# A change to a kernel

A Trainium2 kernel in raw Bass. Each change is traced through the code before it is run; then its result is given, and at the end why.

## The inputs

From the reference program:

~~~python
D_MODEL = 1024
BATCH = 1
SEQ = 512
DEPTH = 1
A_WIDTH = 256
A_GROUPS = 4
A_GDIM = A_WIDTH // A_GROUPS
CHUNK = 128
B_WIDTH = 256
POOL_WINDOWS = (2, 4, 8, 16)
B_GROUPS = len(POOL_WINDOWS)
B_GDIM = B_WIDTH // B_GROUPS
C_HEADS = 4
C_HEAD_DIM = 64
C_VDIM = 2 * C_HEAD_DIM
C_QK_WIDTH = C_HEADS * 2 * C_HEAD_DIM
C_V_WIDTH = C_HEADS * C_VDIM
Q_BLOCK = 128
N_BUCKETS = 32
MAX_EXACT = 16
MAX_DISTANCE = 128
IN_COLS = 2 * A_WIDTH + B_WIDTH + 2 * C_QK_WIDTH + C_V_WIDTH
N_BRANCH = 3
D_FF = 2816
CONV_WIDTH = 3
EPS = 1e-6
MEM_LEN = 256
A_HEADS = 8
A_HEAD_DIM = 64
A_WIDTH_2 = A_HEADS * A_HEAD_DIM
MOBA_BLOCK = 256
MOBA_TOPK = 3
G_HEADS = 4
G_WIDTH = D_MODEL - A_WIDTH_2
G_HEAD_V = G_WIDTH // G_HEADS
G_KEY_WIDTH = G_WIDTH // 2
G_HEAD_K = G_KEY_WIDTH // G_HEADS
G_GATE_RANK = 16
G_GATE_NORM = 16.0
G_CHUNK = 64
MIX_WIDTH = A_WIDTH_2 + G_WIDTH
IN_SPLITS = (A_WIDTH_2, A_WIDTH_2, A_WIDTH_2, G_KEY_WIDTH, G_KEY_WIDTH, G_WIDTH, G_GATE_RANK, G_WIDTH)
X_HEADS = 4
def setup_inputs(seed=0):
    out = dict(first_inputs(seed))
    for name, value in second_inputs(seed + 1).items():
        if name != "x":
            out[name + "_2"] = value
    return out
def setup_inputs(seed=0):
    import zlib
    import numpy as np
    out = dict(_drawn_inputs(seed))
    spreads = {}
    factors = {'b_gate': 8.0,
     'sgu_ln_g': 3.821,
     'sgu_ln_b': 8.0,
     'sgu_b': 2.968,
     'diff_lam': 6.582,
     'conv_b': 8.0,
     'b_gate_2': 2.76,
     'g_norm_2': 3.052,
     'norm_xattn_2': 8.0,
     'norm_mem_2': 7.251,
     'norm_mlp_2': 5.9}
    for name, (base, spread) in spreads.items():
        noise = np.random.default_rng([zlib.crc32(name.encode()), seed]).standard_normal(out[name].shape)
        drawn = base * np.exp(spread * noise) if base else spread * noise
        out[name] = jnp.asarray(drawn.astype(out[name].dtype))
    for name, factor in factors.items():
        out[name] = (out[name] * factor).astype(out[name].dtype)
    return out
~~~

## The kernel

This version passes the check below. Parts that the changes do not touch are left out, as marked.

~~~python
import math
import numpy as np
import concourse.bass as bass
from concourse import mybir
F32 = mybir.dt.float32
F32R = mybir.dt.float32r
U32 = mybir.dt.uint32
ALU = mybir.AluOpType
ACT = mybir.ActivationFunctionType
AX_X = mybir.AxisListType.X
P = 128
D = 1024
KT = D // P
T = 512
# ... lines 15 to 33 left out
M = 256
MT = M // P
# ... lines 36 to 77 left out
        self.mark(ins)
        self.wait()
def pairs_offset(qb):
    return P * (qb * (qb + 1) // 2)
SCORES = pairs_offset(TT)
def turned_offset(kb):
    return P * (kb * TT - kb * (kb - 1) // 2)
class Names:
    pass
def semaphores(nc):
    s = Names()
    def named(names):
        return [nc.alloc_semaphore(name) for name in names.split()]
    (s.panel_done, s.lo_ready, s.hi_ready, s.evac) = named(
        "panel_done lo_ready hi_ready evac")
    (s.steps, s.vec_in, s.consts_in, s.early_in) = named(
        "steps vec_in consts_in early_in")
    (s.line_in, s.lines_out, s.lines_set, s.line_done) = named(
        "line_in lines_out lines_set line_done")
    (s.line_copied, s.x_hi, s.x_squared, s.h_ready) = named(
        "line_copied x_hi x_squared h_ready")
    (s.sums, s.col_done, s.mean_ready, s.pow_done) = named(
        "sums col_done mean_ready pow_done")
    (s.rs_ready, s.row_done, s.row_ready, s.u_ready) = named(
        "rs_ready row_done row_ready u_ready")
    (s.va_gelu, s.ln_mean, s.ln_pow, s.v_normed) = named(
        "va_gelu ln_mean ln_pow v_normed")
    (s.ws_masked, s.spatial_done, s.pooled, s.poolmm_done) = named(
        "ws_masked spatial_done pooled poolmm_done")
    (s.lam_dots, s.lam_exps, s.v_done, s.qk_hi) = named(
        "lam_dots lam_exps v_done qk_hi")
    (s.qk_ready, s.v_hi, s.v_ready, s.bias_in) = named(
        "qk_ready v_hi v_ready bias_in")
    (s.score_done, s.scored, s.negated, s.exped) = named(
        "score_done scored negated exped")
    (s.blended, s.turned, s.turned_hi, s.turned_ready) = named(
        "blended turned turned_hi turned_ready")
    (s.pv_done, s.o_evac, s.gated, s.o_squared) = named(
        "pv_done o_evac gated o_squared")
    (s.ocol_done, s.omean_ready, s.opow_done) = named(
        "ocol_done omean_ready opow_done")
    (s.orow_done, s.o_normed, s.yc_hi, s.yc_ready) = named(
        "orow_done o_normed yc_hi yc_ready")
    (s.yab_written, s.yab_hi, s.yab_ready, s.m_summed) = named(
        "yab_written yab_hi yab_ready m_summed")
    (s.m_hi, s.m_ready, s.tapped, s.conved) = named(
        "m_hi m_ready tapped conved")
    (s.gelued, s.acted, s.act_hi, s.act_ready) = named(
        "gelued acted act_hi act_ready")
    (s.out_done, s.x_second, s.sums2, s.act_steps) = named(
        "out_done x_second sums2 act_steps")
    (s.pow_a, s.mean_b, s.rowa_done, s.rowa_ready) = named(
        "pow_a mean_b rowa_done rowa_ready")
    (s.mem_in, s.mem_hi, s.mem_sq, s.mem_sums) = named(
        "mem_in mem_hi mem_sq mem_sums")
    (s.mem_ready, s.mcol_done, s.mmean_ready, s.mpow_done) = named(
        "mem_ready mcol_done mmean_ready mpow_done")
    (s.mrow_done, s.mrow_ready, s.late_in) = named(
        "mrow_done mrow_ready late_in")
    (s.logit_done, s.logit_abs, s.soft_ready, s.b_ready) = named(
        "logit_done logit_abs soft_ready b_ready")
    (s.b_exped, s.qb_ready, s.kd_shift, s.kd_exped) = named(
        "b_exped qb_ready kd_shift kd_exped")
    (s.kd_ready, s.kd_turned, s.kd_copied, s.last_exped) = named(
        "kd_ready kd_turned kd_copied last_exped")
    (s.updates_done, s.states_ready, s.shifted, s.level_exped) = named(
        "updates_done states_ready shifted level_exped")
    (s.level_ready, s.level_done, s.level_taken, s.og_done) = named(
        "level_ready level_done level_taken og_done")
    (s.og_evac, s.og_squared, s.gcol_done, s.gmean_ready) = named(
        "og_evac og_squared gcol_done gmean_ready")
    (s.gpow_done, s.grow_done, s.og_normed) = named(
        "gpow_done grow_done og_normed")
    (s.y_hi, s.y_ready, s.xq_hi, s.xq_ready) = named(
        "y_hi y_ready xq_hi xq_ready")
    (s.xscore_done, s.xneg) = named(
        "xscore_done xneg")
    (s.xexped, s.xblended, s.xturned, s.xturned_hi) = named(
        "xexped xblended xturned xturned_hi")
    (s.xturned_ready, s.xpv_done, s.ox_hi, s.ox_ready) = named(
        "xturned_ready xpv_done ox_hi ox_ready")
    (s.acted2, s.act2_hi, s.act2_ready, s.final_scaled) = named(
        "acted2 act2_hi act2_ready final_scaled")
    (s.mem_scaled, s.silued) = named(
        "mem_scaled silued")
    s.a_cleared, s.ke_cleared, s.q_scaled, s.qk_product = named("a_cleared ke_cleared q_scaled qk_product")
    (s.xk_hi, s.xk_ready, s.xv_hi, s.xv_ready) = named(
        "xk_hi xk_ready xv_hi xv_ready")
    s.load = named(" ".join(f"load{n}" for n in range(RING)))
    s.x_in = named(" ".join(f"x_in{n}" for n in range(4)))
    return s
def build(nc, dram, out):
    s = semaphores(nc)
    b = place(nc)
    scratch = nc.dram_tensor("bias_lines", (HEADS, P * LINE), F32).ap()
    line_dram = nc.dram_tensor("bias_line", (HEADS, LINE), F32).ap()
    with nc.Block() as block:
        @block.sync
        def _(sp):
            sync_program(nc, sp, s, b, dram, scratch, out)
        @block.scalar
        def _(act):
            scalar_program(nc, act, s, b, dram, scratch, line_dram)
        @block.vector
        def _(dve):
            vector_program(nc, dve, s, b)
        @block.gpsimd
        def _(pool):
            gpsimd_program(nc, pool, s, b)
        @block.tensor
        def _(pe):
            tensor_program(nc, pe, s, b)
KB = 1024
def place(nc):
    b = Names()
    base = (nc.sbuf_base + 31) // 32 * 32
    def at(name, offset, shape, dt=F32):
        return nc.alloc_sbuf_tensor_at(name, [P] + shape, dt, offset=base + int(offset))
    off = [0]
    def nxt(name, shape, dt=F32):
        start = off[0]
        off[0] += (4 * int(np.prod(shape)) + 31) // 32 * 32
        return at(name, start, shape, dt)
    b.x = nxt("x", [KT, T])
    b.hh = nxt("hh", [KT, T], F32R)
    b.hl = nxt("hl", [KT, T], F32R)
    b.stage = nxt("stage", [RING, D])
    b.wh = nxt("wh", [RING, D], F32R)
    b.wl = nxt("wl", [RING, D], F32R)
    b.rrow = nxt("rrow", [T])
    b.sumsq = nxt("sumsq", [T])
    b.tmp = nxt("tmp", [2, T])
    b.diag = nxt("diag", [2, T])
    b.consts = nxt("consts", [2, P])
    b.vec = nxt("vec", [NVEC])
    b.half_bg = nxt("half_bg", [24])
    b.gg = nxt("gg", [8])
    b.small = nxt("small", [96])
    b.mx = nxt("mx", [8])
    b.neg = nxt("neg", [8])
    b.sums = nxt("sums", [8])
    b.rec = nxt("rec", [8])
    b.turn = nxt("turn", [8])
    b.small2 = nxt("small2", [64])
    r0 = off[0]
    R = lambda kb: r0 + kb * KB
    b.qk = at("qk", R(0), [8, T])
    b.v = at("v", R(16), [TT, 512])
    b.qh = at("qh", R(24), [T], F32R)
    b.ql = at("ql", R(26), [T], F32R)
    b.kh = at("kh", R(28), [T], F32R)
    b.kl = at("kl", R(30), [T], F32R)
    b.vh = at("vh", R(32), [TT, P], F32R)
    b.vl = at("vl", R(34), [TT, P], F32R)
    b.s = at("s", R(36), [2, SCORES])
    b.th = at("th", R(46), [SCORES], F32R)
    b.tl = at("tl", R(51), [SCORES], F32R)
    b.ga = at("ga", R(56), [16, T])
    b.yab = at("yab", R(88), [4, T])
    b.o = at("o", R(96), [4, T])
    b.bias = at("bias", R(104), [T])
    b.lines = at("lines", R(24), [LINE])
    b.u = at("u", R(56), [2, T])
    b.va = at("va", R(60), [TT, 256])
    b.early = at("early", R(64), [D])
    b.ws = at("ws", R(68), [4, P])
    b.inv = at("inv", R(70), [2, T])
    b.xb = at("xb", R(74), [2, T + 16])
# ... lines 246 to 266 left out
    b.mem = at("mem", R(60), [KT, M])
# ... lines 268 to 270 left out
    b.memh = at("memh", R(84), [KT, M], F32R)
    b.meml = at("meml", R(92), [KT, M], F32R)
    b.kx = at("kx", R(100), [KT, M])
    b.mrow = at("mrow", R(108), [M])
    b.msum = at("msum", R(109), [M])
# ... lines 276 to 301 left out
    b.kxh = at("kxh", R(8), [2, M], F32R)
    b.kxl = at("kxl", R(10), [2, M], F32R)
    b.vxh = at("vxh", R(12), [MT, 256], F32R)
    b.vxl = at("vxl", R(14), [MT, 256], F32R)
    b.xs = at("xs", R(16), [TT, M])
# ... lines 307 to 318 left out
    b.ps = nc.alloc_psum_tensor("ps", [P, 8, 512], F32)
# ... lines 320 to 362 left out
def sync_program(nc, sp, s, b, dram, scratch, out):
# ... lines 364 to 366 left out
    sp.wait_ge(s.x_in[1], 16)
    sp.dma_start(b.stage[:, 1, :], stream[1]).then_inc(s.load[1], 16)
    sp.wait_ge(s.x_in[2], 16)
    for p in range(2, RING):
        sp.dma_start(b.stage[:, p, :], stream[p]).then_inc(s.load[p], 16)
    sp.wait_ge(s.x_in[3], 16)
# ... lines 373 to 390 left out
def scalar_program(nc, act, s, b, dram, scratch, line_dram):
# ... lines 392 to 396 left out
    for c in range(4):
        act.dma_start(b.x[:, 2 * c:2 * c + 2, :], dram["x"][:, 2 * c:2 * c + 2, :]).then_inc(s.x_in[c], 16)
# ... lines 399 to 405 left out
    def x_parts(k, name, evac, sums=None):
        if sums is not None:
            act.wait_ge(s.sums, sums)
        if evac is not None:
            act.wait_ge(s.evac, evac + 1)
        AR(b.hh[:, k, :], b.x[:, k, :], ACT.Copy, scale=col(b, name, k)).then_inc(s.x_hi, 1)
    def x_square(k, half):
        AR(b.tmp[:, half, :], b.x[:, k, :], ACT.Square).then_inc(s.x_squared, 1)
    def row(n):
        act.wait_ge(s.row_done, n)
        A(b.rrow[:], b.ps[:, 7, :], ACT.Copy).then_inc(s.row_ready, 1)
# ... lines 417 to 420 left out
    for k in range(KT):
        if k % 2 == 0:
            act.wait_ge(s.x_in[k // 2], 16)
        x_parts(k, "attn_norm_g", None)
    hi(Panel(1))
    for k in range(KT):
        if k >= 2:
            act.wait_ge(s.sums, k)
# ... lines 429 to 464 left out
    def exp_pair(qb):
        for c in range(2):
            n = 4 * c + qb
            sc = b.s[:, c, pairs_offset(qb):pairs_offset(qb + 1)]
            A(sc, sc, ACT.Exp, bias=b.neg[:, n:n + 1], accum_out=b.sums[:, n:n + 1]).then_inc(s.exped, 1)
# ... lines 470 to 516 left out
    for i in range(2):
        for u in range(4):
            hi(Panel(P_PROJ + u + RING + RING * i))
            act.wait_ge(s.m_summed, 4 * i + u + 1)
            AR(b.mh[:, 4 * i + u, :], b.tmp[:, 0, :], ACT.Copy, scale=0.5).then_inc(s.m_hi, 1)
    def residual_loop(p0, e0, name, norm):
        act.wait_ge(s.sums, 9 * norm + 1)
        def body(i):
            for u in range(4):
                hi(Panel(p0 + u + RING + RING * i) if isinstance(i, int) else Panel(p0 + u + RING, RING, i))
                x_parts(4 * i + u, name, e0 + 4 * i + u, 9 * norm + 4 * i + u)
                x_square(4 * i + u, u % 2)
        if p0 in (P_XO, P_WOUT):
            body(0)
            body(1)
        else:
            with act.Fori(0, 2) as i:
                body(i)
    residual_loop(P_WOUT, E_WOUT, "ffn_norm_g", 1)
    def up_body(i, first):
        for a in range(2):
            j = 2 * i + a
            hi(Panel(P_UP + 2 * a + RING, RING, i))
            if first and a == 0:
                row(2)
            act.wait_ge(s.evac, E_UP + 4 * i + 2 * a + 1)
            AR(b.cb[:, a, :], b.gb[:, a, 2:], ACT.Identity, bias=col(b, "conv_b", j),
              scale=col(b, "conv2", j)).then_inc(s.tapped, 1)
            act.wait_ge(s.conved, j + 1)
            A(b.cb[:, a, :], b.cb[:, a, :], ACT.Gelu).then_inc(s.gelued, 1)
            hi(Panel(P_UP + 2 * a + 1 + RING, RING, i))
            act.wait_ge(s.acted, j + 1)
            AR(b.ah[:, j, :], b.tmp[:, a, :], ACT.Copy).then_inc(s.act_hi, 1)
    up_body(0, True)
    with act.Fori(1, FT1 // 2) as i:
        up_body(i, False)
    act.wait_ge(s.sums, 19)
    for i in range(2):
        for c in range(4):
            k = 4 * i + c
            for m in range(3):
                hi(Panel(P_DOWN + 12 * i + 3 * c + m + RING))
            act.wait_ge(s.sums, 18 + k)
            act.wait_ge(s.sums2, 1 + k)
            act.wait_ge(s.evac, E_DOWN + k + 1)
            AR(b.hh[:, k, :], b.x[:, k, :], ACT.Copy, scale=b.gg[:, bass.ds(k, 1)]).then_inc(s.x_hi, 1)
            x_square(k, c % 2)
            AR(b.sq2[:, c % 2, :], b.x[:, k, :], ACT.Square,
              scale=col(b, "final_norm_g", k)).then_inc(s.x_second, 1)
    block2_scalar(nc, act, s, b, dram, scratch, A, AR, hi, row, x_parts, x_square, residual_loop, exp_pair)
def bias_tile(scratch, h):
    row = scratch[h, P - 1:P - 1 + (LINE - 1) * P]
    return row.rearrange("(p j) -> p j", p=P)[:, 0:T]
def bias_tiles(scratch, h):
    rows = scratch[bass.ds(h, 2), P - 1:P - 1 + (LINE - 1) * P]
    return rows.rearrange("h (p j) -> p h j", p=P)[:, :, 0:T]
def vector_program(nc, dve, s, b):
    V = nc.vector
    st = Steps(dve, s.steps)
    def bank(e):
        return b.ps[:, e % 4, :]
    def lo(p):
        if isinstance(p.index, int) and p.index >= P_END:
            return
        dve.wait_ge(s.hi_ready, p.index + 1)
        wh, wl = parts_of(b, p)
        V.tensor_tensor(wl, b.stage[:, p.slot, :], f32(wh), ALU.subtract).then_inc(s.lo_ready, 1)
    def evac_row(p, e, dst, slot):
        dve.wait_ge(s.panel_done, p.index + 1)
        V.tensor_tensor(dst, b.ps[:, slot, :], b.rrow[:], ALU.mult).then_inc(s.evac, 1)
    def x_rest(k, name, count):
        dve.wait_ge(s.x_hi, count)
        scale = b.gg[:, bass.ds(k, 1)] if name == "gg" else col(b, name, k)
        V.scalar_tensor_tensor(b.hl[:, k, :], b.x[:, k, :], scale, f32(b.hh[:, k, :]),
                               ALU.mult, ALU.subtract).then_inc(s.h_ready, 1)
    def x_sum(half, count, sums):
        dve.wait_ge(s.x_squared, count)
        dve.wait_ge(s.sums, sums)
        V.tensor_tensor(b.sumsq[:], b.sumsq[:], b.tmp[:, half, :], ALU.add).then_inc(s.sums, 1)
    def mean(n, width=D, eps=1e-6):
        dve.wait_ge(s.col_done, n)
        V.tensor_scalar(b.mean, b.ps[:, 7, 0:4], 1.0 / width, eps, ALU.mult, ALU.add).then_inc(s.mean_ready, 1)
    st.mark(V.memset(b.expo, -0.5))
    V.memset(b.sumsq[:], 0.0).then_inc(s.sums, 1)
    for buf in (b.xb[:, 0, 0:16], b.xb[:, 1, 0:16], b.s1[:, 0:16], b.s2[:, 0:16]):
        st.mark(V.memset(buf, 0.0))
    lo(Panel(0))
    dve.wait_ge(s.vec_in, 16)
    for k in range(KT):
        if k % 2 == 0:
            dve.wait_ge(s.x_in[k // 2], 16)
        x_rest(k, "attn_norm_g", k + 1)
    lo(Panel(1))
    for k in range(KT):
        x_sum(k % 2, k + 1, k + 1)
        if k in (1, 5):
            lo(Panel(2 + k // 4))
    st.mark(V.tensor_scalar(b.half_bg[:], b.vec[:, VEC["b_gate"]:VEC["b_gate"] + 24], 0.5, None, ALU.mult))
    st.mark(V.tensor_scalar(b.subln, col(b, "subln", 0), 1.0 - LAM_INIT, None, ALU.mult))
    st.mark(V.tensor_tensor(b.gg[:], b.vec[:, VEC["final_norm_g"]:VEC["final_norm_g"] + 8],
                            b.vec[:, VEC["norm_mix"]:VEC["norm_mix"] + 8], ALU.mult))
    dve.wait_ge(s.early_in, 64)
    lam = b.early[:, 768:1024].rearrange("p (a c d) -> p a c d", a=2, c=2)
    prod = b.tmp[:, 0, 0:128].rearrange("p (a d) -> p a d", a=2)
    st.link(V.tensor_tensor(prod, lam[:, :, 0, :], lam[:, :, 1, :], ALU.mult))
    V.tensor_reduce(b.lam_d, prod, AX_X, ALU.add).then_inc(s.lam_dots, 1)
    dve.wait_ge(s.consts_in, 16)
    mean(1)
    dve.wait_ge(s.pow_done, 1)
    dve.wait_ge(s.row_ready, 1)
    evac_row(Panel(P_U), E_U, b.u[:, 0, :], 0)
    lo(Panel(P_U + RING))
    evac_row(Panel(P_U + 1), E_U + 1, b.u[:, 1, :], 1)
    lo(Panel(P_U + 1 + RING))
    lo(Panel(P_VA + RING))
    dve.wait_ge(s.panel_done, P_VA + 2)
    for t in range(TT):
        ins = V.tensor_scalar(b.va[:, t, :], b.ps[:, 2 + t // 2, 256 * (t % 2):256 * (t % 2) + 256],
                              b.rs[:, t:t + 1], None, ALU.mult)
        if t % 2:
            ins.then_inc(s.evac, 1)
    lo(Panel(P_VA + 1 + RING))
    evac_row(Panel(P_POOL), E_POOL, b.xb[:, 0, 16:], 0)
    lo(Panel(P_POOL + RING))
    dve.wait_ge(s.va_gelu, 1)
    for t in range(TT):
        st.link(V.bn_stats(b.ln_stats[:, 6 * t:6 * t + 6], b.va[:, t, :]))
        st.link(V.bn_aggr(b.ln_mv[:, 2 * t:2 * t + 2], b.ln_stats[:, 6 * t:6 * t + 6]))
    var = b.ln_mv.rearrange("p (t c) -> p t c", c=2)
    V.tensor_scalar(b.ln_var, var[:, :, 1], 1e-5, None, ALU.add).then_inc(s.ln_mean, 1)
    evac_row(Panel(P_POOL + 1), E_POOL + 1, b.xb[:, 1, 16:], 1)
    lo(Panel(P_POOL + 1 + RING))
    dve.wait_ge(s.ln_pow, 1)
    for t in range(TT):
        st.mark(V.tensor_scalar(b.va[:, t, :], b.va[:, t, :], b.ln_mv[:, 2 * t:2 * t + 1], b.ln_rs[:, t:t + 1],
                                ALU.subtract, ALU.mult))
    st.wait()
    st.link(V.tensor_tensor(b.va[:], b.va[:], b.early[:, 256:512].unsqueeze(1).to_broadcast([P, TT, 256]),
                            ALU.mult))
    V.tensor_tensor(b.va[:], b.va[:], b.early[:, 512:768].unsqueeze(1).to_broadcast([P, TT, 256]),
                    ALU.add).then_inc(s.v_normed, 1)
    def wsum(dst, src, shift, parts):
        st.link(V.tensor_tensor(dst[parts, 16:], src[parts, 16:], src[parts, 16 - shift:16 + T - shift], ALU.add))
    every, high, low = slice(0, P), slice(64, P), slice(0, 64)
    x0, x1 = b.xb[:, 0, :], b.xb[:, 1, :]
    dve.wait_ge(s.evac, E_POOL + 2)
    wsum(b.s1, x0, 1, every)
    wsum(b.s2, b.s1, 2, high)
    for parts, src in ((low, b.s1), (high, b.s2)):
        st.mark(V.tensor_tensor(b.pool[parts, 0, :], src[parts, 16:], b.inv[parts, 0, :], ALU.mult))
    st.wait()
    V.tensor_tensor(b.pool[:, 0, :], b.pool[:, 0, :], x0[:, 16:], ALU.subtract).then_inc(s.pooled, 1)
    wsum(b.s1, x1, 1, every)
    wsum(b.s2, b.s1, 2, every)
    wsum(b.s1, b.s2, 4, every)
    wsum(b.s2, b.s1, 8, high)
    for parts, src in ((low, b.s1), (high, b.s2)):
        st.mark(V.tensor_tensor(b.pool[parts, 1, :], src[parts, 16:], b.inv[parts, 1, :], ALU.mult))
    st.wait()
    V.tensor_tensor(b.pool[:, 1, :], b.pool[:, 1, :], x1[:, 16:], ALU.subtract).then_inc(s.pooled, 1)
    dve.wait_ge(s.lam_exps, 1)
    st.link(V.tensor_tensor(b.nlam, b.lam_e[:, 1:2], b.lam_e[:, 0:1], ALU.subtract))
    st.link(V.tensor_scalar(b.nlam, b.nlam, -LAM_INIT, None, ALU.add))
    with dve.Fori(0, 2) as i:
        for u in range(RING):
            e = E_Q + u
# ... lines 683 to 723 left out
    with dve.Fori(0, 4) as i:
# ... lines 725 to 730 left out
        for u in range(4):
# ... lines 732 to 742 left out
            if u == 1:
                dve.wait_ge(s.exped, 8 * i + 8)
                st.link(V.reciprocal(b.rec[:, 0:4], b.sums[:, 0:4]))
# ... lines 746 to 748 left out
                st.link(V.reciprocal(b.rec[:, 4:8], b.sums[:, 4:8]))
# ... lines 750 to 789 left out
    for i in range(2):
        for u in range(4):
# ... lines 792 to 800 left out
            branch(2, b.gatec[:, j, :], b.sumsq[:])
# ... lines 802 to 804 left out
            V.tensor_tensor(b.tmp[:, 0, :], b.tmp[:, 0, :], b.sumsq[:], ALU.add).then_inc(s.m_summed, 1)
# ... lines 806 to 811 left out
    def residual_loop(p0, e0, name, norm):
        V.memset(b.sumsq[:], 0.0).then_inc(s.sums, 1)
# ... lines 814 to 857 left out
    V.memset(b.sumsq[:], 0.0).then_inc(s.sums, 1)
# ... lines 859 to 875 left out
    block2_vector(nc, dve, s, b, st, lo, evac_row, mean, x_rest, x_sum, residual_loop,
                  score_pair)
def act_rest(nc, dve, s, b, j, half):
    dve.wait_ge(s.act_hi, j + 1)
    dve.wait_ge(s.acted, j + 1)
    nc.vector.tensor_tensor(b.al[:, j, :], b.tmp[:, half, :], f32(b.ah[:, j, :]),
                            ALU.subtract).then_inc(s.act_ready, 1)
def gpsimd_program(nc, pool, s, b):
    G = nc.gpsimd
    G.memset(b.lines[0:HEADS, T:LINE], NEG).then_inc(s.lines_set, 1)
    pool.wait_ge(s.early_in, 64)
    G.affine_select(out=b.ws[:], in_=b.ws[:], compare_op=ALU.is_ge, fill=0.0, base=0,
                    pattern=[[0, 4], [1, P]], channel_multiplier=-1).then_inc(s.ws_masked, 1)
    def power(n):
        pool.wait_ge(s.mean_ready, n)
        G.tensor_tensor(b.rs, b.mean, b.expo[:, 0:4], ALU.pow).then_inc(s.pow_done, 1)
    power(1)
    pool.wait_ge(s.ln_mean, 1)
    G.tensor_tensor(b.ln_rs, b.ln_var, b.expo[:, 0:4], ALU.pow).then_inc(s.ln_pow, 1)
    pool.wait_ge(s.omean_ready, 1)
    G.tensor_tensor(b.ors, b.omean, b.expo, ALU.pow).then_inc(s.opow_done, 1)
    power(2)
    pool.wait_ge(s.mean_ready, 3)
    G.tensor_tensor(b.rsa, b.mean, b.expo[:, 0:4], ALU.pow).then_inc(s.pow_a, 1)
    pool.wait_ge(s.mean_b, 1)
    G.tensor_tensor(b.rs, b.mean, b.expo[:, 0:4], ALU.pow).then_inc(s.pow_done, 1)
    pool.wait_ge(s.mmean_ready, 1)
    G.tensor_tensor(b.mrs, b.mmean, b.expo[:, 0:MT], ALU.pow).then_inc(s.mpow_done, 1)
    pool.wait_ge(s.pv_done, 12)
    pool.wait_ge(s.v_ready, 8)
    pool.wait_ge(s.turned_ready, 48)
    G.memset(b.a[:], 0.0).then_inc(s.a_cleared, 1)
    pool.wait_ge(s.panel_done, P_VG + 4)
    G.memset(b.ke[:], 0.0).then_inc(s.ke_cleared, 1)
    for n in range(2):
        pool.wait_ge(s.gmean_ready, n + 1)
        G.tensor_tensor(b.grs[:, 8 * n:8 * n + 8], b.gmean[:, 8 * n:8 * n + 8], b.expo[:, 0:8],
                        ALU.pow).then_inc(s.gpow_done, 1)
    for n in (4, 5, 6):
        power(n)
def tensor_program(nc, pe, s, b):
    MM = nc.tensor.matmul
    def three(out, wh, wl, xh, xl, start, stop):
        MM(out, wh, xh, start=start, stop=False, skip_group_check=True)
        MM(out, wh, xl, start=False, stop=False, skip_group_check=True)
        return MM(out, wl, xh, start=False, stop=stop, skip_group_check=True)
    def begin(p, e):
        pe.wait_ge(s.lo_ready, p.index + 1)
        if e is not None:
            pe.wait_ge(s.evac, e - 3)
    def w(p, a, n=P):
        wh, wl = parts_of(b, p)
        return wh[:, a:a + n], wl[:, a:a + n]
    def features(p, e, slot, xh=None, xl=None, tiles=range(KT), last=KT, width=T, ready=None, between=None):
        xh, xl = (b.hh, b.hl) if xh is None else (xh, xl)
        begin(p, e)
        for n, k in enumerate(tiles):
            for step in (between or {}).get(n, ()):
                step()
            if ready:
                ready(k)
            wh, wl = w(p, P * n)
            ins = three(b.ps[:, slot, 0:width], wh, wl, xh[:, k, 0:width], xl[:, k, 0:width], k == 0, k == last - 1)
        ins.then_inc(s.panel_done, 1)
    def column_sums(n, sums):
        pe.wait_ge(s.sums, sums)
        if n > 1:
            pe.wait_ge(s.row_ready, n - 1)
        for t in range(TT):
            ins = MM(b.ps[:, 7, t:t + 1], b.sumsq[:, P * t:P * t + P], b.ones[:, 0:1], start=True, stop=True)
        ins.then_inc(s.col_done, 1)
    def spread(out, r, n=TT):
        for t in range(n):
            ins = nc.tensor.transpose(out[:, P * t:P * t + P], r[:, t:t + 1].to_broadcast([P, P]), b.ident)
        return ins
    def row(n):
        if n == 3:
            pe.wait_ge(s.rs_ready, 1)
        else:
            pe.wait_ge(s.pow_done, n)
# ... lines 956 to 961 stand in the diff
        p = Panel(P_VA + m)
        if m == 1:
            pe.wait_ge(s.consts_in, 16)
            column_sums(1, 9)
        begin(p, None)
        for k in range(4 * m, 4 * m + 4):
            if k == 6:
                row(1)
            wh, wl = w(p, 256 * (k - 4 * m), 256)
            for t in range(TT):
                tok = slice(P * t, P * t + P)
                ins = three(b.ps[:, 2 + t // 2, 256 * (t % 2):256 * (t % 2) + 256],
                            b.hh[:, k, tok], b.hl[:, k, tok], wh, wl, k == 0 and t % 2 == 0, k == KT - 1)
        ins.then_inc(s.panel_done, 1)
    for u in range(2):
        features(Panel(P_POOL + u), E_POOL + u, u)
    pe.wait_ge(s.line_in, 32)
    MM(b.ps[0:HEADS, 4, :], b.tables[0:NB, :], b.onehot[0:NB, :], start=True, stop=True).then_inc(s.line_done, 1)
    with pe.Fori(0, 2) as i:
        for u in range(RING):
            features(Panel(P_Q + u, RING, i), E_Q + u + RING * i, (E_Q + u) % 4)
    pe.wait_ge(s.v_normed, 1)
    pe.wait_ge(s.ws_masked, 1)
    pe.wait_ge(s.line_copied, 1)
    for f in range(2):
        for c in range(TT):
            for g in range(2):
                ins = MM(b.ps[64 * g:64 * g + 64, 4 + f, P * c:P * c + P],
                         b.va[:, c, 64 * (2 * f + g):64 * (2 * f + g) + 64], b.ws[:, 2 * f + g, :],
                         start=True, stop=True)
        ins.then_inc(s.spatial_done, 1)
    pe.wait_ge(s.pooled, 2)
    for g in range(2):
        part = slice(64 * g, 64 * g + 64)
        for f in range(2):
            ins = MM(b.ps[part, 6 + f, :], b.poolw[part, f, :], b.pool[part, f, :], start=True, stop=True)
            if g:
                ins.then_inc(s.poolmm_done, 1)
    def tokens(first, e0, done, between={}):
        for m in range(4):
            p = Panel(first + m)
            begin(p, None)
            for t in range(TT):
                if (m, t) in between:
                    between[m, t]()
                if m == 0:
                    pe.wait_ge(s.evac, e0 + t - 3)
                for n in range(2):
                    k = 2 * m + n
                    wh, wl = w(p, 512 * n, 512)
                    tok = slice(P * t, P * t + P)
                    ins = three(b.ps[:, (e0 + t) % 4, :], b.hh[:, k, tok], b.hl[:, k, tok], wh, wl,
                                k == 0, k == KT - 1)
                if m == 3 and t < TT - 1:
                    ins.then_inc(done, 1)
            ins.then_inc(s.panel_done, 1)
    tokens(P_V, E_V, s.v_done)
    def score(i, qb):
        if qb >= 2:
            pe.wait_ge(s.scored, 8 * i + 2 * qb - 2)
        width = P * (qb + 1)
        tok = slice(P * qb, P * qb + P)
        for n, (q, k) in enumerate(((b.qh, b.kh), (b.qh, b.kl), (b.ql, b.kh))):
            for c in range(2):
                part = slice(64 * c, 64 * c + 64)
                ins = MM(b.ps[:, 4 + 2 * (qb % 2) + c, 0:width], q[part, tok], k[part, 0:width], start=n == 0,
                         stop=n == 2, skip_group_check=True)
                if n == 2:
                    ins.then_inc(s.score_done, 1)
    def turn(n, kb, c=0):
        if kb == 0:
            pe.wait_ge(s.blended, 4 * n + 4)
        if kb >= 2:
            pe.wait_ge(s.turned_ready, 4 * n + kb - 1)
        for qb in range(kb, TT):
            at = pairs_offset(qb) + P * kb
            ins = nc.tensor.transpose(b.ps[:, 5 + kb % 2, P * (qb - kb):P * (qb - kb) + P],
                                      b.s[:, c, at:at + P], b.ident)
        ins.then_inc(s.turned, 1)
    def values(n, pair, bank):
        pe.wait_ge(s.v_ready, pair + 1)
        for kb in range(TT):
            pe.wait_ge(s.turned_ready, 4 * n + kb + 1)
            at, width = turned_offset(kb), (TT - kb) * P
            ins = three(b.ps[:, bank, kb * P:T], b.vh[:, kb, :], b.vl[:, kb, :], b.th[:, at:at + width],
                        b.tl[:, at:at + width], kb == 0, kb == TT - 1)
# ... lines 1048 to 1063 left out
    for u in range(8):
# ... lines 1065 to 1070 left out
        if u < 2:
            for h in (2 * u, 2 * u + 1):
                pe.wait_ge(s.o_squared, h + 1)
                for t in range(TT):
                    ins = MM(b.ps[:, 7, 4 * h + t:4 * h + t + 1], b.osq[:, h % 2, P * t:P * t + P],
# ... lines 1076 to 1137 left out
    block2_tensor(nc, pe, s, b, MM, three, begin, w, features, column_sums, row, spread, x_ready, tokens, score, turn,
# ... lines 1139 to 1142 left out
def block2_scalar(nc, act, s, b, dram, scratch, A, AR, hi, row, x_parts, x_square, residual_loop, exp_pair):
# ... lines 1144 to 1154 left out
    act.wait_ge(s.mem_scaled, 1)
# ... lines 1156 to 1159 left out
    A(b.mrow[:], b.ps[:, 5, 0:M], ACT.Copy).then_inc(s.mrow_ready, 1)
# ... lines 1161 to 1170 left out
    def pair_body(i, last):
# ... lines 1172 to 1194 left out
        act.wait_ge(s.silued, i + 1)
# ... lines 1196 to 1281 left out
    def exps(h):
# ... lines 1283 to 1285 left out
        for qb in range(TT):
            A(b.xs[:, qb, :], b.ps[:, 4 + qb // 2, M * (qb % 2):M * (qb % 2) + M], ACT.Exp,
              bias=b.neg[:, qb:qb + 1], accum_out=b.sums[:, qb:qb + 1]).then_inc(s.xexped, 1)
# ... lines 1289 to 1330 left out
    def down_loop(p0, e0, last):
        if last:
            act.wait_ge(s.sums, 46)
        def body(i):
            for c in range(4):
# ... lines 1336 to 1338 left out
                if last:
                    act.wait_ge(s.sums, 45 + k)
# ... lines 1341 to 1354 left out
def block2_vector(nc, dve, s, b, st, lo, evac_row, mean, x_rest, x_sum, residual_loop, score_pair):
    V = nc.vector
# ... lines 1357 to 1384 left out
    for u in range(8):
# ... lines 1386 to 1388 left out
        if u == 3:
# ... lines 1390 to 1392 left out
            V.tensor_tensor(b.mem[:], b.mem[:], g.unsqueeze(2).to_broadcast([P, KT, M]),
                            ALU.mult).then_inc(s.mem_scaled, 1)
        if u == 5:
# ... lines 1396 to 1398 left out
            dve.wait_ge(s.mem_scaled, 1)
            V.tensor_tensor(b.meml[:], b.mem[:], f32(b.memh[:]), ALU.subtract).then_inc(s.mem_ready, 1)
            dve.wait_ge(s.mpow_done, 1)
    V.tensor_scalar(b.half_gn, col(b, "g_norm", 0), 0.5, None, ALU.mult).then_inc(s.silued, 1)
# ... lines 1403 to 1407 left out
    def pair_body(i, last):
        def normalise(c, blocks):
            for qb in blocks:
                n = 4 * c + qb
                dve.wait_ge(s.exped, 8 * i + 32 + 2 * qb + c + 1)
                st.link(V.reciprocal(b.rec[:, n:n + 1], b.sums[:, n:n + 1]))
# ... lines 1414 to 1426 left out
        def evac(u):
# ... lines 1428 to 1433 left out
            else:
                dve.wait_ge(s.panel_done, p.index + 1)
                V.tensor_tensor(b.kx[:, 2 * i + u - 2, :], b.ps[:, slot, 0:M], b.mrow[:],
# ... lines 1437 to 1463 left out
        V.scalar_tensor_tensor(b.rg[:, i, :], b.tmp[:, 0, :], 1.0, b.rg[:, i, :], ALU.add,
                               ALU.mult).then_inc(s.silued, 1)
# ... lines 1466 to 1511 left out
    def decayed_keys():
        dve.wait_ge(s.kd_exped, 1)
        V.tensor_tensor(kd, kd, k, ALU.mult).then_inc(s.kd_ready, 1)
        dve.wait_ge(s.silued, 5)
# ... lines 1516 to 1633 left out
    def normalise_x(h):
        dve.wait_ge(s.xexped, 4 * h + 4)
        st.link(V.reciprocal(b.rec[:, 0:4], b.sums[:, 0:4]))
# ... lines 1637 to 1717 left out
    V.memset(b.sumsq[:], 0.0).then_inc(s.sums, 1)
# ... lines 1719 to 1725 left out
def block2_tensor(nc, pe, s, b, MM, three, begin, w, features, column_sums, row, spread, x_ready, tokens, score, turn,
# ... lines 1727 to 1731 left out
    def memory_row():
        pe.wait_ge(s.mpow_done, 1)
        spread(b.ps[:, 5, 0:M], b.mrs, MT).then_inc(s.mrow_done, 1)
    def memory_columns():
        pe.wait_ge(s.mem_sums, 1)
        for t in range(MT):
            ins = MM(b.ps[:, 5, t:t + 1], b.msum[:, P * t:P * t + P], b.ones[:, 0:1], start=True, stop=True)
        ins.then_inc(s.mcol_done, 1)
    for u in range(8):
        features(Panel(P_QA + u), E_QA + u, (E_QA + u) % 4, ready=x_ready(16) if u == 0 else None,
                 between={3: {1: [norm_rows]}, 5: {4: [memory_columns]}, 7: {4: [memory_row]}}.get(u))
        if u == 0:
            pe.wait_ge(s.sums2, 9)
            pe.wait_ge(s.row_ready, 2)
            for t in range(TT):
                MM(b.ps[:, 7, 4 + t:5 + t], b.sum2[:, P * t:P * t + P], b.ones[:, 0:1], start=True, stop=True)
# ... lines 1748 to 1752 left out
    def pair_body(i):
# ... lines 1754 to 1774 left out
        for u in range(4):
            moving = {} if u < 2 else {"xh": b.memh, "xl": b.meml, "width": M}
# ... lines 1777 to 1781 left out
    def logits():
# ... lines 1783 to 1786 left out
        for r in range(2):
            part = slice(64 * r, 64 * r + 16)
            MM(b.ps[:, 6 + r, :], b.wgu[part, P * r:P * r + P], b.glr[part, :], start=True,
# ... lines 1790 to 1794 left out
    for h in range(4):
        part = slice(64 * (h % 2), 64 * (h % 2) + 64)
        MM(b.ps[:, 4 + h, :], b.ones[part, :], b.tmp[part, h // 2, :], start=True, stop=True).then_inc(s.level_done, 1)
# ... lines 1798 to 1820 left out
    for r in range(2):
        for c in range(NC - 1):
            for a in range(2):
                head = 2 * r + a
                ins = MM(b.ps[64 * a:64 * a + 64, 4 + r, P * c:P * c + P], b.kdt[:, r, c, 64 * a:64 * a + 64],
                         b.vg[:, c, P * head:P * head + P], start=True, stop=True, skip_group_check=True)
        ins.then_inc(s.updates_done, 1)
    for level in range(1, len(LEVELS) + 1):
# ... lines 1829 to 1833 left out
        for c in range(2 * TT):
            for a in range(2):
                part = slice(64 * a, 64 * a + 64)
                ins = MM(b.ps[:, (6 if level % 2 else 4) + a, 64 * c:64 * c + 64],
# ... lines 1838 to 1843 left out
    def from_states(h):
        r, part = h // 2, slice(64 * (h % 2), 64 * (h % 2) + 64)
        for c in range(1, NC):
            tok = slice(CHUNK * c, CHUNK * c + CHUNK)
            MM(b.ps[:, 4 + h, tok], b.states[part, r, c, :], b.qb[part, r, tok], start=c == 1,
               stop=False, skip_group_check=True)
    def within(h):
        for t in range(TT):
            tok = slice(P * t, P * t + P)
            ins = MM(b.ps[:, 4 + h, tok], b.vg[:, t, P * h:P * h + P], b.a[:, h // 2, t, h % 2, :], start=False,
                     stop=t == TT - 1, skip_group_check=True)
        ins.then_inc(s.og_done, 1)
    def gated_columns(n):
# ... lines 1857 to 1860 left out
        for h in HEAD_PAIRS[n]:
            pe.wait_ge(s.og_squared, h + 1)
            for t in range(TT):
                ins = MM(b.ps[:, 4 + n, 4 * h + t:4 * h + t + 1], b.gsq[:, h, P * t:P * t + P], b.ones[:, 0:1],
# ... lines 1865 to 1908 left out
    def xscores(h):
# ... lines 1910 to 1913 left out
        for qb in range(TT):
            tok = slice(P * qb, P * qb + P)
            for d in range(2):
                ins = three(b.ps[:, 4 + qb // 2, M * (qb % 2):M * (qb % 2) + M], b.qxh[:, d, tok], b.qxl[:, d, tok],
# ... lines 1918 to 1976 left out
    pe.wait_ge(s.sums, 53)
    pe.wait_ge(s.row_ready, 5)
    for t in range(TT):
        MM(b.ps[:, 7, t:t + 1], b.sumsq[:, P * t:P * t + P], b.ones[:, 0:1], start=t == 0, stop=False,
           skip_group_check=True)
    pe.wait_ge(s.x_squared, 48)
    for t in range(TT):
        ins = MM(b.ps[:, 7, t:t + 1], b.tmp[:, 1, P * t:P * t + P], b.ones[:, 0:1], start=False, stop=True,
# ... lines 1985 to 2021 left out
def layout(a):
# ... lines 2023 to 2051 left out
    return {
# ... lines 2053 to 2055 left out
        "mem": a["mem_2"][0].T.reshape(KT, P, M).transpose(1, 0, 2),
# ... lines 2057 to 2074 left out
~~~

## The check

Each version is built for the chip and then run in the instruction-level simulator with its race detector on. The run must end, and the outputs must be finite and agree with the reference within bounds. A version can fail by a data race, a semaphore race, a deadlock, NaN or inf, wrong values, a read of memory that it has not written, or a refusal by the build. The simulator fills memory that was never written with NaN and refuses most reads of bytes that still belong to an earlier tile. The race detector takes semaphore waits and drains, with what follows from them, as order. Queue order serves between TensorE's matmuls and transposes, except in the row-tile case below; on another engine it does not order a compute instruction's write after an earlier compute instruction's read, whatever the distance. It also counts as data races, when nothing orders them, two engines on one PSUM bank and 32-partition quadrant, reads included; two matmuls from different row tiles of one tiling mode into one bank and quadrant; and two Pool instructions in which different Q7 cores both read or both write the same 16 partitions, the cores being counted from each operand's start partition. A wait on an engine's compute instruction covers its earlier compute instructions. Most reads of SBUF or PSUM bytes last written under another tensor's name are refused, padding included.

## Change 1, to the kernel above

~~~diff
--- before.py
+++ after.py
@@ -956,6 +956,15 @@
         spread(b.ps[:, 7, :], b.rs).then_inc(s.row_done, 1)
     def x_ready(base):
         return lambda k: pe.wait_ge(s.h_ready, base + k + 1)
+    def blank(width):
+        MM(b.ps[:, 4, 0:width], b.sumsq[:, 0:P], b.sumsq[:, 0:width], start=True, stop=True)
+    pe.wait_ge(s.sums, 1)
+    for n in range(3):
+        blank(T)
+    pe.wait_ge(s.x_in[0], 16)
+    blank(T)
+    pe.wait_ge(s.x_hi, 1)
+    blank(M)
     features(Panel(P_U), None, 0, ready=x_ready(0))
     features(Panel(P_U + 1), None, 1)
     for m in range(2):
~~~

### Trace

1. The diff has one hunk, in `tensor_program`, after `x_ready` and before `features(Panel(P_U), ...)`. It adds `blank(width)`, a matmul into `b.ps[:, 4, 0:width]` with stationary `b.sumsq[:, 0:P]` and moving `b.sumsq[:, 0:width]`, `start=True, stop=True`. Five calls follow: three of width T after `pe.wait_ge(s.sums, 1)`, one after `s.x_in[0]` reaches 16, one of width M=256 after `s.x_hi` reaches 1. It touches SBUF `sumsq`, PSUM bank 4, and reads of semaphores `sums`, `x_in[0]`, `x_hi`. No increment is added or removed.

2. Is `sumsq` written before the first read? VectorE runs `V.memset(b.sumsq[:], 0.0).then_inc(s.sums, 1)` near its start, behind only `st.mark(V.memset(b.expo, -0.5))`. The memset covers all 512 columns on 128 partitions under the name `sumsq`. The wait `s.sums >= 1` covers it, so the first three reads see zeros.

3. Operand legality: `sumsq` is F32, placed by `nxt("sumsq", [T])`. Stationary is [128,128], moving [128,512], output [128,512] fp32, which is 2048 bytes, exactly one bank. `column_sums` already feeds `b.sumsq[:, P * t:P * t + P]` as an F32 stationary operand, and a moving F32 operand `b.ones` accompanies it. Both operands start at partition 0. They share one dtype.

4. Who next writes `sumsq`? VectorE's `x_sum(0, 1, 1)` does: `dve.wait_ge(s.x_squared, 1)`, `dve.wait_ge(s.sums, 1)`, then `sumsq = sumsq + tmp`. The blanks read `sumsq` on TensorE. Does anything order that write after the blanks' reads? VectorE's waits before it must be listed: `lo(Panel(0))` waits `hi_ready >= 1`; `vec_in >= 16`; `x_in[0..3] >= 16`; `x_rest` waits `x_hi >= 1..8`; `lo(Panel(1))` waits `hi_ready >= 2`; then `x_squared >= 1`.

5. Which of those come from TensorE? `x_in` is incremented by ScalarE's DMAs. `x_hi` comes from `x_parts(k, "attn_norm_g", None)` with evac None and sums None, hence no wait on TensorE. `hi_ready` comes from ScalarE's `hi`, whose body is left out. For panels 0 and 1 the ring slots are fresh, filled by `stage` DMAs in `sync_program`, which wait at most on `x_in[1]`; nothing there needs a matmul to have run. `x_squared` comes from ScalarE's square of x into `tmp`, whose loop waits `s.sums >= k` for k >= 2 only. None of these follows a TensorE increment.

6. Could TensorE's own first increment be an earlier link? Its first is `panel_done` at the end of `features(Panel(P_U))`, after all blanks. VectorE first waits on `panel_done` in `evac_row(Panel(P_U), ...)`, after all eight `x_sum` calls and `mean(1)`. A panel refill, waiting on `panel_done`, matters from panel P_U + RING on; `lo(Panel(2))` and `lo(Panel(3))` sit inside the x_sum loop after k=1 and k=5, already past the first write at k=0.

7. So the write at k=0 is unordered against all five blank reads. For the last blank: TensorE waits `x_hi >= 1`, then reads columns 0..255. VectorE goes on after `x_hi >= 8` and `x_squared >= 1`. In time the blank would likely finish earlier, but that is distance, not order; different engines are ordered only by semaphores. This is a write after read across engines with no chain.

8. Does the value matter? If the write overtook, the blank would produce a nonzero product in bank 4, which nobody reads before `line_done`'s matmul overwrites with `start=True`. The outcome would be numerically harmless, yet the race check counts the access pair itself.

9. Bank 4 next: the following printed TensorE write is the `va` projection into banks 2 and 3, then `MM(b.ps[0:HEADS, 4, :], b.tables..., start=True)`, in TensorE queue order. Bank 4's reader for the line comes after `line_done`. Rows 4..127 are later overwritten by the spatial matmuls with `start=True`. No earlier reader of bank 4 is printed.

10. Semaphore waits: `sums >= 1`, `x_in[0] >= 16` and `x_hi >= 1` are monotone. `x_in[0]` has one DMA. `sums` is incremented only by VectorE in this phase. No deadlock: none of these producers waits on TensorE.

11. Weighing: memory contents, legality and progress all hold. The unordered pair is the blanks' read of `sumsq` against `x_sum`'s first in-place add. It exists on every schedule, since no VectorE wait before it descends from TensorE. The forecast is a data race on SBUF `sumsq`. The left-out body of `hi` is the only unseen link, and panels 0 and 1 give it no TensorE event to wait for that follows the blanks.

Verdict before the run: it fails with a data race (chance of passing: 7 in 100).

### Result

The version failed with a data race.

~~~text
RaceCondition: Single-core race (core 0)
WRITE(sumsq_56) without proper synchronization with prior op READ(sumsq_56) which is PE instruction #4, but this WRITE is only synchronized with PE instructions through #0.
Prior Instruction I-4661 :  PE Matmult wait:S[x_in0]>=16 out=[dt.float32@ps_set+2048:[[4096, 128], [1, 512]]] in=[dt.float32@sumsq_56_set:[[512, 128], [1, 512]], dt.float32@sumsq_56_set:[[512, 128], [1, 128]]] start_tensor_calc=True stop_tensor_calc=True tile_size=(128, 128) tile_position=(0, 0) 
Current Instruction I-2159 : DVE TensorTensor wait:S[sums]>=1 out=[dt.float32@sumsq_56_set:[[512, 128], [1, 512]]] in=[dt.float32@sumsq_56_set:[[512, 128], [1, 512]], dt.float32@tmp_57_set:[[1024, 128], [1, 512]]] op=AluOpType.add  update:S[sums]++1
~~~

## Trying a fix

Steps 4 to 7 found this: the READ is the fourth `blank`, waiting `x_in0` at 16; the WRITE is the first `x_sum`, whose `sums` wait gives no TensorE order (#0). The repair here orders that write after all five blanks.

~~~diff
--- before.py
+++ after.py
@@ -164,4 +164,5 @@
     (s.xk_hi, s.xk_ready, s.xv_hi, s.xv_ready) = named(
         "xk_hi xk_ready xv_hi xv_ready")
+    (s.warmed,) = named("warmed")
     s.load = named(" ".join(f"load{n}" for n in range(RING)))
     s.x_in = named(" ".join(f"x_in{n}" for n in range(4)))
@@ -608,4 +609,5 @@
         x_rest(k, "attn_norm_g", k + 1)
     lo(Panel(1))
+    dve.wait_ge(s.warmed, 1)
     for k in range(KT):
         x_sum(k % 2, k + 1, k + 1)
@@ -958,5 +960,5 @@
         return lambda k: pe.wait_ge(s.h_ready, base + k + 1)
     def blank(width):
-        MM(b.ps[:, 4, 0:width], b.sumsq[:, 0:P], b.sumsq[:, 0:width], start=True, stop=True)
+        return MM(b.ps[:, 4, 0:width], b.sumsq[:, 0:P], b.sumsq[:, 0:width], start=True, stop=True)
     pe.wait_ge(s.sums, 1)
     for n in range(3):
@@ -965,5 +967,5 @@
     blank(T)
     pe.wait_ge(s.x_hi, 1)
-    blank(M)
+    blank(M).then_inc(s.warmed, 1)
     features(Panel(P_U), None, 0, ready=x_ready(0))
     features(Panel(P_U + 1), None, 1)
~~~

The last blank raises `warmed` on completion, which covers the four before it, and VectorE waits for it before its first `x_sum`. The blanks need only the memset, `x_in[0]` and the first `x_hi`, all produced before that wait without TensorE, so no cycle arises. The semaphore has one increment and one wait, and no other count moves. What remains is the semaphore total and a hidden conflict on bank 4, both of which look unlikely. Chance of passing: 91 in 100.

The patched version passed the check.

The pass confirms that the increment on the last `blank` and `dve.wait_ge(s.warmed, 1)` order the write, without a deadlock or a conflict on bank 4; the patched version was not run on a chip. It cures the fault and keeps all five blanks. It gives up the overlap of the first `x_sum` with them. A wait on `warmed` before ScalarE's first `x_square` should also do, since the first `x_sum` waits for `x_squared`; that is reasoned from the code, not run. The forecast's "without TensorE" leaned on left-out lines of `scalar_program`.

## Why change 1 failed

The rule that decides the case is in the Trainium skill's overview of the architecture: engines run in parallel and are ordered only through semaphores. Before the change, TensorE's first printed read of `sumsq` was in `column_sums(1, 9)`, behind `pe.wait_ge(s.sums, sums)`, so it followed all eight adds.

On a chip the order would be equally open, but the printed lines show no harm. The blanks' product goes only to bank 4. The line matmul and the spatial matmuls, all `start=True`, later overwrite it, and the blanks do not alter `sumsq`. That is reasoned from code, not run.

The trace in hindsight. Steps 4 to 7 decided it: the waits ahead of the first `x_sum` were listed and none descended from TensorE.

Step 9 is false: "the following printed TensorE write is the `va` projection into banks 2 and 3". Directly after the blanks come `features(Panel(P_U), None, 0, ...)` and `features(Panel(P_U + 1), None, 1)`, into banks 0 and 1. The finding does not depend on it.

Steps 5, 6 and 11 rested on the left-out body of `hi` and the rest of `sync_program`. Step 11 is wrong to call `hi` "the only unseen link": lines of `sync_program` and of `scalar_program` ahead of the first square are left out too. The message settles that doubt for the race. Step 9's "Rows 4..127" takes `HEADS` as 4, which is not printed. The trace named no second fault, and the patched version showed none.

To carry over. When filler matmuls are added that read an existing SBUF buffer, find the buffer's next writer on another engine and check that its semaphore waits descend from a TensorE increment raised by the last of those reads or by a later compute instruction or drain of TensorE. A wait that covers the buffer's initialisation says nothing about its later overwrite.
